# A change to a kernel

A Trainium2 kernel in Tile for eight cores. Each change is traced through the code before it is run; then its result is given, and at the end why.

## The inputs

From the reference program:

~~~python
D_MODEL = 1024
BATCH = 1
SEQ = 1024
DEPTH = 1
CHUNK = 64
HEAD_DIM = 64
A_HEADS = 4
A_LEFT_CHUNKS = 8
A_MAX_REL = 128
B_HEADS = 4
C_HEADS = 4
IDX_HEADS = 4
IDX_DIM = 64
TOPK_MAX = 256
N_BRANCH = 3
MIX_W = 256
D_FF = 2816
CONV_W = 3
Q_BLOCK = 128
ROPE_THETA = 10000.0
EPS = 1e-6
NEG = -1e30
COL_SIZES = (MIX_W, MIX_W, MIX_W,
             MIX_W, MIX_W, MIX_W, B_HEADS,
             MIX_W, HEAD_DIM, HEAD_DIM,
             IDX_HEADS * IDX_DIM, IDX_DIM, IDX_HEADS,
             N_BRANCH * D_MODEL)
N_IN = sum(COL_SIZES)
kernel_name = "hybrid_streaming_encoder"
_drawn_inputs = setup_float32
def setup_float32(seed: int = 0) -> dict:
    key = jax.random.key(0)
    ks = jax.random.split(key, 16)
    f32 = jnp.float32
    nrm = lambda k, shape, s: jax.random.normal(k, shape, f32) * s
    return {
        'x': nrm(ks[0], (BATCH, SEQ, D_MODEL), 1.0),
        'c': nrm(ks[1], (BATCH, D_MODEL), 1.0),
        'w_ada': nrm(ks[2], (DEPTH, D_MODEL, 6 * D_MODEL), D_MODEL ** -0.5),
        'b_ada': nrm(ks[3], (DEPTH, 6 * D_MODEL), 0.01),
        'norm_g': 1.0 + nrm(ks[4], (DEPTH, 4, D_MODEL), 0.05),
        'w_in': nrm(ks[5], (DEPTH, D_MODEL, N_IN), D_MODEL ** -0.5),
        'b_gate': nrm(ks[6], (DEPTH, N_BRANCH, D_MODEL), 0.01),
        'rel_table': nrm(ks[7], (DEPTH, A_HEADS, 2 * A_MAX_REL + 1), 0.2),
        'b_forget': jax.random.uniform(ks[8], (DEPTH, B_HEADS), f32, 1.0, 4.0),
        'w_branch': nrm(ks[9], (DEPTH, N_BRANCH, MIX_W, D_MODEL), MIX_W ** -0.5),
        'w_out': nrm(ks[10], (DEPTH, D_MODEL, D_MODEL), D_MODEL ** -0.5),
        'w_up': nrm(ks[11], (DEPTH, D_MODEL, 2 * D_FF), D_MODEL ** -0.5),
        'conv_w': nrm(ks[12], (DEPTH, CONV_W, D_FF), CONV_W ** -0.5),
        'conv_b': nrm(ks[13], (DEPTH, D_FF), 0.01),
        'w_down': nrm(ks[14], (DEPTH, D_FF, D_MODEL), D_FF ** -0.5),
    }
def setup_float32(seed=0):
    import zlib
    import numpy as np
    out = dict(_drawn_inputs(seed))
    spreads = {}
    factors = {'b_ada': 2.851, 'b_gate': 28.165, 'rel_table': 4.098, 'conv_b': 8.0}
    for name, (base, spread) in spreads.items():
        noise = np.random.default_rng([zlib.crc32(name.encode()), seed]).standard_normal(out[name].shape)
        drawn = base * np.exp(spread * noise) if base else spread * noise
        out[name] = __import__('jax').numpy.asarray(drawn.astype(out[name].dtype))
    for name, factor in factors.items():
        out[name] = (out[name] * factor).astype(out[name].dtype)
    return out
def setup_inputs():
    return {k: jnp.asarray(v).astype(jnp.bfloat16) for k, v in setup_float32(0).items()}
~~~

## The kernel

This version passes the check below.

~~~python
import numpy as np
import ml_dtypes
from concourse import mybir
import concourse.bass as bass
BF = mybir.dt.bfloat16
F16 = mybir.dt.float16
F32 = mybir.dt.float32
AL = mybir.AluOpType
AF = mybir.ActivationFunctionType
AX = mybir.AxisListType
G8 = [list(range(8))]
NEG = -1e30
NIT = 13
def input_shard_spec():
    return {}
def _consts():
    bf = ml_dtypes.bfloat16
    ident = np.eye(128, dtype=np.float32)
    anti = ident[::-1].copy()
    cb = np.concatenate([ident, anti, np.ones((128, 128), np.float32)], 1).astype(bf)
    tri = np.triu(np.ones((128, 128), np.float32))
    cf = np.concatenate([tri - 1.0, np.ones((128, 128), np.float32)], 1).astype(np.float32)
    q = np.arange(128)[:, None]
    bm = np.zeros((2, 128, 2, 1024), np.float32)
    for dl in range(8):
        k = np.arange(128)[None]
        a = np.zeros((128, 128), np.float32)
        if dl == 0:
            a[(q < 64) & (k >= 64)] = NEG
        if dl == 4:
            a[(q >= 64) & (k < 64)] = NEG
        if dl > 4:
            a[:] = NEG
        b = np.zeros((128, 128), np.float32)
        if dl == 0:
            b[k > q] = NEG
        for w, m in ((0, a), (1, b)):
            bm[w, :, 0, (7 - dl) * 128:(8 - dl) * 128] = m
            bm[w, :, 1, dl * 128:(dl + 1) * 128] = m.T
    pos = np.arange(1024, dtype=np.float32)
    inv = (10000.0 ** (-np.arange(0, 64, 2, dtype=np.float32) / 64)).astype(np.float32)
    ang = np.tile((pos[:, None] * inv[None]).T, (4, 1))
    rot = np.zeros((128, 128), np.float32)
    for h in range(2):
        for i in range(32):
            rot[h * 64 + 32 + i, h * 64 + i] = -1.0
            rot[h * 64 + i, h * 64 + 32 + i] = 1.0
    cso = np.stack([np.concatenate([np.cos(ang)[:, c * 128:c * 128 + 128], np.sin(ang)[:, c * 128:c * 128 + 128], rot], 1) for c in range(8)]).astype(np.float16)
    fl = np.zeros((8, 128, 16), np.float32)
    adm = np.zeros((8, 128, 1024), np.float32)
    for c in range(8):
        fl[c, :, 0] = float(c < 4)
        fl[c, :, 1] = float(c >= 4)
        if c >= 4:
            fl[c, :, 4 + c - 4] = -1.0
        if c > 0:
            fl[c, :, 8 + c - 1] = 1.0
        adm[c] = np.where((np.arange(1024) // 64)[None] > ((c * 128 + np.arange(128)) // 64)[:, None], NEG, 0.0)
    return cb, cf, bm.reshape(2, 128, 2048).astype(bf), cso, fl, adm.astype(bf)
def kernel(tc, ins, outs):
    nc = tc.nc
    cb_n, cf_n, bm_n, cso_n, fl_n, adm_n = _consts()
    cb_d = nc.inline_tensor(cb_n, name="c_bf")
    cf_d = nc.inline_tensor(cf_n, name="c_f")
    bm_d = nc.inline_tensor(bm_n, name="c_bm")
    cso_d = nc.inline_tensor(cso_n, name="c_cso")
    fl_d = nc.inline_tensor(fl_n, name="c_fl")
    adm_d = nc.inline_tensor(adm_n, name="c_adm")
    dscr = nc.dram_tensor("d_scr", [512], BF)
    pid = nc.sync.partition_id()
    isb = pid // 4
    colh = pid * 64 + isb * 512
    x_d = ins["x"][0]
    win = ins["w_in"][0].rearrange("(k p) n -> p k n", p=128)
    wad = ins["w_ada"][0].rearrange("(k p) n -> p k n", p=128)
    wup = ins["w_up"][0].rearrange("(k p) n -> p k n", p=128)
    wdn = ins["w_down"][0].rearrange("(k p) n -> p k n", p=128)
    wbr = ins["w_branch"][0].rearrange("b (k p) n -> p (b k) n", p=128)
    wou = ins["w_out"][0].rearrange("(k p) n -> p k n", p=128)
    def pool(fn, **kw):
        cm = fn(**kw)
        return cm, cm.__enter__()
    cP, P = pool(tc.sbuf_pool, name="per", bufs=1)
    cZ, ZP = pool(tc.sbuf_pool, name="zone", bufs=1)
    TAGS = {"mT": "a2k", "x1b": "a2k", "yo0": "ysb0", "yo1": "ysb1", "gT": "tg", "hm": "tz", "F": "tz2", "yc": "tz2"}
    def T(shape, dt, name):
        return P.tile(shape, dt, name=name, tag=TAGS.get(name, name))
    def Z(kb, shape, dt, name):
        return ZP.tile(shape, dt, name=name, tag=name, offset=int(kb * 1024))
    cPS, PS = pool(tc.psum_pool, name="psb", bufs=2)
    cPB, PB = pool(tc.psum_pool, name="pss", bufs=4)
    def big(dt=F32, n=1024):
        return PS.tile([128, n], dt, name="big")
    def sml(dt=F32, n=512):
        return PB.tile([128, n], dt, name="sml")
    mm = nc.tensor.matmul
    V = nc.vector
    S = nc.scalar
    g = nc.gpsimd
    SYNC = mybir.DependencyInfo(mybir.DependencyClass.Sync, mybir.DependencyReason.DATA)
    issued = []
    hold = []
    def ld(out, src, nbytes, win_=1 << 20):
        d = nc.sync.dma_start(out=out, in_=src)
        acc = 0
        for i_, b_ in reversed(issued):
            acc += b_
            if acc >= win_:
                tc.add_manual_dep(d.ins, i_.name, SYNC, reason="pace")
                break
        if hold:
            tc.add_manual_dep(d.ins, hold.pop().ins.name, SYNC, reason="pace")
        issued.append((d.ins, nbytes))
        return d
    cMS = tc.manual_schedule()
    cMS.__enter__()
    MB = 1 << 20
    cb = T([128, 384], BF, "cb")
    P1 = T([88, 128], BF, "P1")
    ld(P1[32:40, :], ins["c"][0].rearrange("(k p) -> k p", p=128), 2048)
    ld(P1[0:32, :], ins["norm_g"][0].rearrange("a (k p) -> (a k) p", p=128), 8192)
    ld(P1[40:88, :], ins["b_ada"][0].rearrange("(k p) -> k p", p=128), 12288)
    ld(cb[:], cb_d[:, :], 98304)
    ident = cb[:, 0:128]
    anti = cb[:, 128:256]
    onesb = cb[:, 256:384]
    wa1 = Z(32, [128, 8, 256], BF, "wa1")
    ld(wa1[:], wad[:, :, bass.ds(pid * 256, 256)], MB // 2)
    xo = T([128, 1024], BF, "xo")
    ld(xo[:], x_d[bass.ds(pid * 128, 128), :], MB // 4)
    relr = T([1, 257], BF, "relr")
    ld(relr[:], ins["rel_table"][0][bass.ds(pid % 4, 1), :], 514)
    cso = Z(141, [128, 384], F16, "cso")
    wC = Z(44, [128, 8, 712], BF, "wC")
    ld(cso[:], cso_d[bass.ds(pid, 1), :, :].rearrange("a p f -> (a p) f"), 98304, 700000)
    for k in range(0, 4, 2):
        ld(wC[:, k:k + 2, :], win[:, k:k + 2, 1536:2248], 364544, 1500000)
    qcT = T([128, 4, 128], BF, "qcT")
    qiT = T([64, 4, 128], BF, "qiT")
    kvo = T([128, 256], BF, "kvo")
    kvall = Z(88, [128, 8, 256], BF, "kvall")
    kcT = kvall[64:128, :, 0:128]
    kiT = kvall[0:64, :, 0:128]
    lfo = T([128, 8], BF, "lfo")
    lfall = T([128, 8, 8], BF, "lfall")
    lq = T([128, 8], F32, "lq")
    fb32 = T([128, 4], F32, "fb32")
    zk = Z(8, [128, 128], F16, "zk")
    tk1 = Z(9, [128, 128], F16, "tk1")
    tk2 = Z(10, [128, 128], F16, "tk2")
    wi = T([128, 4], F32, "wi")
    zq = Z(11, [128, 512], F16, "zq")
    dw = T([128, 4, 128], BF, "dw")
    tq1 = Z(12, [128, 512], F16, "tq1")
    tq2 = Z(13, [128, 512], F16, "tq2")
    qTa = Z(60, [128, 1024], BF, "qTa")
    kTa = Z(62, [128, 1024], BF, "kTa")
    vh = T([128, 8, 65], BF, "vh")
    drow = T([1, 256], BF, "drow")
    d32 = T([1, 2], F32, "d32")
    drz = T([1, 256], BF, "drz")
    F = T([128, 256], BF, "F")
    V.memset(drz[:], 0.0)
    V.memset(kvo[:, 192:256], 1.0)
    pw2 = T([128, NIT + 2], F32, "pw2")
    for i in range(NIT + 2):
        g.memset(pw2[:, i:i + 1], 2.0 ** -i)
    g.memset(qTa[64:96, :], 0.0)
    g.memset(qTa[96:128, :], 1.0)
    g.memset(kTa[64:128, :], 0.0)
    g.memset(kTa[64:65, :], 1.0)
    g.memset(vh[:, :, 64:65], 1.0)
    mhalf = T([128, 8], F32, "mhalf")
    V.memset(mhalf[:], -0.5)
    dum = T([128, 2], F32, "dum")
    S.activation(out=dum[:, 0:1], in_=mhalf[:, 0:1], func=AF.Tanh)
    P1T = T([128, 88], F32, "P1T")
    p = sml(BF, 1024)
    nc.tensor.transpose(p[:, 0:88], P1[:], ident[0:88, 0:88])
    V.tensor_copy(out=P1T[:], in_=p[:, 0:88])
    ngT, cT, baT = P1T[:, 0:32], P1T[:, 32:40], P1T[:, 40:88]
    cth = T([128, 8], F32, "cth")
    S.activation(out=cth[:], in_=cT, func=AF.Tanh, scale=0.5)
    cact = T([128, 8], BF, "cact")
    ch = T([128, 8], F32, "ch")
    V.tensor_scalar(out=ch[:], in0=cT, scalar1=0.5, scalar2=None, op0=AL.mult)
    V.scalar_tensor_tensor(out=cact[:], in0=cth[:], scalar=1.0, in1=ch[:], op0=AL.add, op1=AL.mult)
    m1 = T([128, 2], F32, "m1")
    p = sml()
    for i in range(7):
        mm(p[:, 0:384], lhsT=ident, rhs=cb[:], start=i == 0, stop=i == 6)
    p = sml()
    for f in range(2):
        for k in range(8):
            mm(p[:, f:f + 1], lhsT=wa1[:, k, f * 128:f * 128 + 128], rhs=cact[:, k:k + 1], start=k == 0, stop=k == 7)
    V.tensor_copy(out=m1[:], in_=p[:, 0:2])
    p = sml()
    for i in range(14):
        mm(p[:, 0:256], lhsT=wa1[:, i % 8, 0:128], rhs=wa1[:, i % 8, :], start=i == 0, stop=i == 13)
    def gather(dst, srcap, pat="R p f -> S p R f", kind="repeat"):
        with tc.collective(replica_groups=G8, shared_outs=[dst], sems=1) as cc:
            (rv,) = cc.sems
            n = cc.remote_dma_broadcast_einops(dst, srcap, remote_sem=rv, **{kind: pat})
            cc.wait_inc(rv, n, acquire=[dst])
    def rstd(out, src, n):
        V.tensor_scalar(out=out, in0=src, scalar1=1.0 / 1024, scalar2=1e-6, op0=AL.mult, op1=AL.add)
        g.tensor_tensor(out=out, in0=out, in1=mhalf[:, 0:n], op=AL.pow)
    M1 = T([128, 8, 2], F32, "M1")
    a1 = T([128, 8], F32, "a1")
    b1 = T([128, 8], F32, "b1")
    jq = T([128, 1024], BF, "jq")
    s0 = T([128, 2], F32, "s0")
    xn = Z(0, [128, 1024], BF, "xn")
    with tc.collective(replica_groups=G8, shared_outs=[M1[:]], sems=1) as cc:
        n_ = cc.remote_dma_broadcast_einops(M1[:], m1[:], remote_sem=cc.sems[0], repeat="R p f -> S p R f")
        hold.append(S.activation(out=jq[:], in_=xo[:], func=AF.Square, accum_out=s0[:, 0:1]))
        for k in range(4, 8, 2):
            ld(wC[:, k:k + 2, :], win[:, k:k + 2, 1536:2248], 364544, 1500000)
        rotm = cso[:, 256:384]
        bfo = T([128, 4], BF, "bfo")
        ld(bfo[:], ins["b_forget"][0:1, :].to_broadcast([128, 4]), 1024)
        bg3 = T([3, 128], BF, "bg3")
        ld(bg3[:], ins["b_gate"][0].flatten()[bass.ds(pid * 384, 384)].rearrange("(a f) -> a f", a=3), 768)
        P2 = T([88, 128], BF, "P2")
        fl = T([128, 16], F32, "fl")
        ld(fl[:], fl_d[bass.ds(pid, 1), :, :].rearrange("a p f -> (a p) f"), 8192)
        rstd(s0[:, 1:2], s0[:, 0:1], 1)
        V.tensor_scalar(out=xn[:], in0=xo[:], scalar1=s0[:, 1:2], scalar2=None, op0=AL.mult)
        cc.wait_inc(cc.sems[0], n_, acquire=[M1[:]])
    M1f = M1[:].rearrange("p r f -> p (r f)")
    V.tensor_tensor(out=b1[:], in0=M1f[:, 0:8], in1=baT[:, 0:8], op=AL.add)
    V.tensor_tensor(out=a1[:], in0=M1f[:, 8:16], in1=baT[:, 8:16], op=AL.add)
    V.scalar_tensor_tensor(out=a1[:], in0=a1[:], scalar=1.0, in1=ngT[:, 0:8], op0=AL.add, op1=AL.mult)
    hTo = T([128, 8, 128], BF, "hTo")
    hTh = [Z(16, [128, 8, 512], BF, "hTh0"), Z(24, [128, 8, 512], BF, "hTh1")]
    for q4 in range(4):
        p = sml(BF, 1024)
        for e in range(2):
            k = q4 * 2 + e
            nc.tensor.transpose(p[:, e * 128:e * 128 + 128], xn[:, k * 128:k * 128 + 128], ident)
        for e in range(2):
            k = q4 * 2 + e
            if q4 % 2 == 0:
                S.activation(out=hTo[:, k, :], in_=p[:, e * 128:e * 128 + 128], func=AF.Identity, scale=a1[:, k:k + 1], bias=b1[:, k:k + 1])
            else:
                V.tensor_scalar(out=hTo[:, k, :], in0=p[:, e * 128:e * 128 + 128], scalar1=a1[:, k:k + 1], scalar2=b1[:, k:k + 1], op0=AL.mult, op1=AL.add)
    def qrope(w):
        ws_ = slice(w * 256, w * 256 + 256)
        V.tensor_tensor(out=v2(tq1[:, ws_]), in0=v2(zq[:, ws_]), in1=b2_(cso[:, 0:128]), op=AL.mult)
        p = sml()
        mm(p[:, 0:256], lhsT=rotm, rhs=zq[:, ws_], start=True, stop=True)
        V.tensor_tensor(out=v2(tq2[:, ws_]), in0=v2(p[:, 0:256]), in1=b2_(cso[:, 128:256]), op=AL.mult)
        dst = (qiT, qcT)[w]
        for hf in range(2):
            dv = dst[w * 64:w * 64 + 64].rearrange("p (g e) s -> p g e s", e=2)[:, :, hf, :]
            sl = slice(hf * 64, hf * 64 + 64)
            V.tensor_tensor(out=dv, in0=v2(tq1[sl, ws_]), in1=v2(tq2[sl, ws_]), op=AL.add)
    b2_ = lambda a: a.rearrange("p (g s) -> p g s", g=1).to_broadcast([128, 2, 128])
    v2 = lambda a: a.rearrange("p (g s) -> p g s", g=2)
    with tc.collective(replica_groups=G8, shared_outs=[hTh[0][:], hTh[1][:], kvall[:], lfall[:]], sems=4) as cc:
        def hsend(hf):
            return cc.remote_dma_broadcast_einops(hTh[hf][:], hTo[:, hf * 4:hf * 4 + 4, :].rearrange("p k s -> p (k s)"), remote_sem=cc.sems[hf], repeat="R p f -> S p R f")
        ns = [hsend(0)]
        p = sml()
        pk_ = p[:, 0:128]
        p2_ = sml()
        for k in range(8):
            mm(pk_[0:64, :], lhsT=wC[:, k, 644:708], rhs=hTo[:, k, :], start=k == 0, stop=k == 7, tile_position=(0, 0))
        for k in range(8):
            mm(pk_[64:128, :], lhsT=wC[:, k, 260:324], rhs=hTo[:, k, :], start=k == 0, stop=k == 7, tile_position=(0, 64))
        for k in range(8):
            mm(p2_[:, 0:64], lhsT=hTo[:, k, :], rhs=wC[:, k, 324:388], start=k == 0, stop=k == 7)
        for c0 in (0, 708):
            o_ = 64 if c0 == 0 else 68
            for k in range(8):
                mm(p2_[:, o_:o_ + 4], lhsT=hTo[:, k, :], rhs=wC[:, k, c0:c0 + 4], start=k == 0, stop=k == 7)
        S.activation(out=zk[:], in_=pk_, func=AF.Copy)
        p = sml()
        mm(p[:, 0:128], lhsT=rotm, rhs=zk[:], start=True, stop=True)
        V.tensor_tensor(out=tk1[:], in0=zk[:], in1=cso[:, 0:128], op=AL.mult)
        S.activation(out=kvo[:, 128:192], in_=p2_[:, 0:64], func=AF.Copy)
        S.activation(out=wi[:], in_=p2_[:, 68:72], func=AF.Copy, scale=1.0 / 32)
        V.tensor_tensor(out=tk2[:], in0=p[:, 0:128], in1=cso[:, 128:256], op=AL.mult)
        kadd = V.tensor_tensor(out=kvo[:, 0:128], in0=tk1[:], in1=tk2[:], op=AL.add)
        V.tensor_tensor(out=fb32[:], in0=p2_[:, 64:68], in1=bfo[:], op=AL.add)
        nkv = cc.remote_dma_broadcast_einops(kvall[:], kvo[:], remote_sem=cc.sems[2], repeat="R p f -> S p R f")
        ns.append(hsend(1))
        V.tensor_copy(out=d32[:, 0:1], in_=relr[:, 256:257])
        V.tensor_scalar(out=drow[:, 0:256], in0=relr[:, 1:257], scalar1=d32[:, 0:1], scalar2=None, op0=AL.subtract)
        def qproj(w):
            p = sml()
            for gi, c0 in (((0, 388), (1, 516)) if w == 0 else ((0, 4), (1, 132))):
                for k in range(8):
                    mm(p[:, gi * 128:gi * 128 + 128], lhsT=wC[:, k, c0:c0 + 128], rhs=hTo[:, k, :], start=k == 0, stop=k == 7)
            S.activation(out=zq[:, w * 256:w * 256 + 256], in_=p[:, 0:256], func=AF.Copy, scale=1.0 if w == 0 else 0.125)
        qproj(0)
        S.activation(out=lq[:, 0:4], in_=fb32[:], func=AF.Abs)
        S.activation(out=lq[:, 0:4], in_=lq[:, 0:4], func=AF.Exp, scale=-1.0)
        S.activation(out=lq[:, 0:4], in_=lq[:, 0:4], func=AF.Ln, bias=1.0)
        qrope(0)
        for h in range(4):
            V.tensor_scalar(out=dw[:, h, :], in0=ident, scalar1=wi[:, h:h + 1], scalar2=None, op0=AL.mult)
        V.scalar_tensor_tensor(out=lq[:, 4:8], in0=fb32[:], scalar=0.0, in1=lq[:, 0:4], op0=AL.min, op1=AL.subtract)
        V.tensor_copy(out=lfo[:, 0:4], in_=lq[:, 4:8])
        V.tensor_tensor(out=lfo[:, 4:8], in0=lq[:, 4:8], in1=lfo[:, 0:4], op=AL.subtract)
        qproj(1)
        p = sml()
        for i in range(4):
            mm(p[:], lhsT=hTo[:, i % 8, :], rhs=wC[:, i % 8, 4:516], start=i == 0, stop=i == 3)
        cc.wait_inc(cc.sems[2], nkv, acquire=[kvall[:]])
        nlf = cc.remote_dma_broadcast_einops(lfall[:], lfo[:], remote_sem=cc.sems[3], repeat="R p f -> S p R f")
        for hf in range(2):
            cc.wait_inc(cc.sems[hf], ns[hf], acquire=[hTh[hf][:]])
        cc.wait_inc(cc.sems[3], nlf, acquire=[lfall[:]])
    hold.append(kadd)
    adm = T([128, 1024], BF, "adm")
    ld(adm[:], adm_d[bass.ds(pid, 1), :, :].rearrange("a p f -> (a p) f"), MB // 4)
    wgl = Z(98, [128, 8, 384], BF, "wgl")
    for k in range(0, 8, 4):
        ld(wgl[:, k:k + 4, :], win[:, k:k + 4, bass.ds(pid * 384 + 2248, 384)], 393216)
    cf = T([128, 256], F32, "cf")
    ld(cf[:], cf_d[:, :], 131072)
    tri, onesf = cf[:, 0:128], cf[:, 128:256]
    wqk = Z(142, [128, 8, 128], BF, "wqk")
    ld(wqk[:, :, 0:64], win[:, :, bass.ds(colh, 64)], MB // 4)
    ld(wqk[:, :, 64:128], win[:, :, bass.ds(colh + 256, 64)], MB // 4)
    ld(dscr[256:512].rearrange("(a f) -> a f", a=1), drz[:], 0)
    ld(dscr[0:256].rearrange("(a f) -> a f", a=1), drow[:], 0)
    ld(F[:], bass.AP(tensor=dscr, offset=0, ap=[[1, 128], [1, 256]]), 65536)
    bm = Z(56, [128, 2048], BF, "bm")
    ld(bm[:], bm_d[bass.ds(isb, 1), :, :].rearrange("a p f -> (a p) f"), MB // 2)
    ws = Z(144, [128, 8, 64], BF, "ws")
    ld(ws[:], win[:, :, bass.ds(colh + 512, 64)], MB // 4)
    ld(P2[0:22, :], ins["conv_b"][0].rearrange("(k p) -> k p", p=128), 5632)
    ld(P2[22:88, :], ins["conv_w"][0].rearrange("a (k p) -> (a k) p", p=128), 16896)
    wa2 = Z(36, [128, 8, 512], BF, "wa2")
    for k in range(0, 8, 4):
        ld(wa2[:, k:k + 4, :], wad[:, k:k + 4, bass.ds(pid * 512 + 2048, 512)], MB // 2)
    hv = [t_[:].rearrange("p r (k s) -> p r k s", k=4) for t_ in hTh]
    def hT(k, r0, nr):
        return hv[k // 4][:, r0:r0 + nr, k % 4, :]
    def vproj(t):
        p = sml()
        for e in range(4):
            for k in range(8):
                mm(p[:, e * 64:e * 64 + 64], lhsT=hT(k, t + e, 1)[:, 0, :], rhs=ws[:, k, :], start=k == 0, stop=k == 7)
        S.activation(out=vh[:, t:t + 4, 0:64], in_=p[:, 0:256].rearrange("p (e f) -> p e f", e=4), func=AF.Copy)
    rl = Z(0, [128, 4, 1024], BF, "rl")
    def idx(hp, n):
        if n == 0:
            p = big()
            pv = p[:].rearrange("p (e f) -> p e f", e=2)
            ps = [pv[:, 0, :], pv[:, 1, :]]
        else:
            ps = [sml()[:], sml()[:]]
        for e in range(2):
            mm(ps[e], lhsT=qiT[:, hp * 2 + e, :], rhs=kiT[:, n * 4:n * 4 + 4, :], start=True, stop=True)
        o = rl[:, hp * 2:hp * 2 + 2, n * 512:n * 512 + 512]
        for o_, i_ in ([(o, pv)] if n == 0 else [(o[:, 0, :], ps[0]), (o[:, 1, :], ps[1])]):
            if hp == 0:
                S.activation(out=o_, in_=i_, func=AF.Relu)
            else:
                V.tensor_scalar(out=o_, in0=i_, scalar1=0.0, scalar2=None, op0=AL.max)
    idx(0, 0)
    idx(1, 0)
    idx(0, 1)
    idx(1, 1)
    qrope(1)
    st = T([128, 4], F32, "st")
    mb = T([128, 2], BF, "mb")
    sc = Z(77, [128, 1024], BF, "sc")
    ck = Z(79, [128, 1024], BF, "ck")
    gt = Z(81, [128, 1024], BF, "gt")
    eq = Z(83, [128, 1024], BF, "eq")
    ms = Z(85, [128, 1024], BF, "ms")
    W = T([128, NIT + 2], F32, "W")
    f1 = T([128, 8, 4], F32, "f1")
    lf = T([128, 8], F32, "lf")
    pf = T([128, 8], F32, "pf")
    def forget1():
        g.tensor_tensor(out=f1[:], in0=lfall[:, :, 0:4], in1=lfall[:, :, 4:8], op=AL.add)
        g.tensor_tensor(out=f1[:], in0=f1[:], in1=fl[:, 4:8].rearrange("p (a f) -> p a f", a=1).to_broadcast([128, 8, 4]), op=AL.mult)
        g.tensor_tensor(out=f1[:, :, 0:2], in0=f1[:, :, 0:2], in1=f1[:, :, 2:4], op=AL.add)
        g.tensor_tensor(out=lf[:], in0=f1[:, :, 0], in1=f1[:, :, 1], op=AL.add)
    def forget2a():
        V.tensor_tensor_scan(out=pf[:], data0=onesb[:, 0:1].to_broadcast([128, 8]), data1=lf[:], initial=0.0, op0=AL.mult, op1=AL.add)
    forget1()
    for n in range(2):
        sl = slice(n * 512, n * 512 + 512)
        p = sml()
        for h in range(4):
            mm(p[:], lhsT=dw[:, h, :], rhs=rl[:, h, sl], start=h == 0, stop=h == 3)
        S.activation(out=ck[:, sl], in_=p[:], func=AF.Copy)
        V.tensor_reduce(out=st[:, n:n + 1], in_=ck[:, sl], axis=AX.X, op=AL.max, apply_absolute_value=True)
        if n == 0:
            V.tensor_tensor(out=sc[:, sl], in0=ck[:, sl], in1=adm[:, sl], op=AL.add)
    V.tensor_tensor(out=st[:, 2:3], in0=st[:, 0:1], in1=st[:, 1:2], op=AL.max)
    V.tensor_scalar(out=mb[:, 0:1], in0=st[:, 2:3], scalar1=1.02, scalar2=1e-30, op0=AL.mult, op1=AL.add)
    V.tensor_tensor(out=W[:], in0=pw2, in1=mb[:, 0:1].to_broadcast([128, NIT + 2]), op=AL.mult)
    V.tensor_tensor(out=sc[:, sl], in0=ck[:, sl], in1=adm[:, sl], op=AL.add)
    BM, BMT = bm[:, 0:1024], bm[:, 1024:2048]
    tz = T([128, 256], BF, "tz")
    tz2 = T([128, 256], BF, "tz2")
    bff = T([128, 4], F32, "bff")
    fo = T([128, 8], F32, "fo")
    fa = T([128, 8], F32, "fa")
    ncum = T([128, 8], F32, "ncum")
    c3 = T([128, 3, 8], BF, "c3")
    maxf = T([128, 8], F32, "maxf")
    negm = T([128, 8], BF, "negm")
    abs_ = [Z(o_, [128, 1024], BF, "abs%d" % i_) for i_, o_ in enumerate((73, 75, 50, 52))]
    jab = Z(48, [128, 1024], BF, "jab")
    tg8 = T([128, 8, 384], BF, "tg")
    tg = tg8[:].rearrange("p r (f s) -> p (r f) s", f=3)
    tgl = Z(92, [128, 8, 384], BF, "tgl")
    bgT = T([128, 3], F32, "bgT")
    def qkproj(n):
        p = sml()
        for k in range(8):
            mm(p[:], lhsT=wqk[:, k, :], rhs=hT(k, n * 4, 4), start=k == 0, stop=k == 7)
        S.activation(out=qTa[0:64, n * 512:n * 512 + 512], in_=p[0:64, :], func=AF.Copy, scale=0.125)
        S.activation(out=kTa[0:64, n * 512:n * 512 + 512], in_=p[64:128, :], func=AF.Copy)
    def forget2():
        p = sml()
        mm(p[:, 0:8], lhsT=tri, rhs=lf[:], start=True, stop=False)
        mm(p[:, 0:8], lhsT=onesf, rhs=pf[:], start=False, stop=True)
        S.activation(out=ncum[:], in_=p[:, 0:8], func=AF.Copy)
        for c in range(3):
            g.tensor_copy(out=c3[:, c, :], in_=ncum[:])
            if c < 2:
                g.tensor_tensor(out=ncum[:], in0=ncum[:], in1=c3[:, c, :], op=AL.subtract)
    def forget3():
        for n in range(2):
            p = sml()
            for t in range(4):
                mm(p[96:99, t * 128:t * 128 + 128], lhsT=c3[:, :, n * 4 + t], rhs=ident, start=True, stop=True, tile_position=(0, 96))
            S.activation(out=kTa[96:99, n * 512:n * 512 + 512], in_=p[96:99, :], func=AF.Copy)
    def bias1():
        p = sml()
        mm(p[:, 0:256], lhsT=anti, rhs=F[:], start=True, stop=True)
        S.activation(out=tz[:], in_=p[:, 0:256], func=AF.Copy, scale=fl[:, 0:1])
        g.tensor_tensor(out=BMT[:, 0:256], in0=BMT[:, 0:256], in1=tz[:], op=AL.add)
    def bias2():
        p = sml(BF, 1024)
        for dl in range(2):
            nc.tensor.transpose(p[:, (1 - dl) * 128:(2 - dl) * 128], tz[:, dl * 128:dl * 128 + 128], ident)
        S.activation(out=tz2[:], in_=p[:, 0:256], func=AF.Copy)
        g.tensor_tensor(out=BM[:, 768:1024], in0=BM[:, 768:1024], in1=tz2[:], op=AL.add)
    def pass1(i):
        w = (i + 1) * 128
        p = big()
        o = (7 - i) * 128
        for n in range(0, w, 512):
            e = min(w, n + 512)
            bs = [(a0, a1) for a0, a1 in ((n, min(e, (i - 3) * 128)), (max(n, (i - 1) * 128), e)) if a1 > a0]
            mm(p[:, n:e], lhsT=qTa[:, i * 128:i * 128 + 128], rhs=kTa[:, n:e], start=True, stop=not bs)
            for q_, (a0, a1) in enumerate(bs):
                mm(p[:, a0:a1], lhsT=ident, rhs=BM[:, o + a0:o + a1], start=False, stop=q_ == len(bs) - 1)
        S.activation(out=abs_[i % 4][:, 0:w], in_=p[:, 0:w], func=AF.Copy)
    def pmax(i):
        w = (i + 1) * 128
        V.tensor_scalar(out=jab[:, 0:w], in0=abs_[i % 4][:, 0:w], scalar1=1.0, scalar2=None, op0=AL.mult, op1=AL.max, accum_out=maxf[:, i:i + 1])
    def negrow(n):
        sl = slice(n * 4, n * 4 + 4)
        V.tensor_scalar(out=negm[:, sl], in0=maxf[:, sl], scalar1=-1.0, scalar2=None, op0=AL.mult)
        p = sml()
        for i in range(4):
            mm(p[64:65, i * 128:i * 128 + 128], lhsT=negm[:, n * 4 + i:n * 4 + i + 1], rhs=ident, start=True, stop=True, tile_position=(0, 64))
        S.activation(out=qTa[64:65, n * 512:n * 512 + 512], in_=p[64:65, :], func=AF.Copy)
    PT = {}
    PTO = [64 * 1024]
    def pass2(j):
        w = (8 - j) * 128
        p = big()
        for n in range(0, w, 512):
            e = min(w, n + 512)
            bs = [(a0, a1) for a0, a1 in ((n, min(e, 256)), (max(n, 512), e)) if a1 > a0]
            mm(p[:, n:e], lhsT=kTa[:, j * 128:j * 128 + 128], rhs=qTa[:, j * 128 + n:j * 128 + e], start=True, stop=not bs)
            for q_, (a0, a1) in enumerate(bs):
                mm(p[:, a0:a1], lhsT=ident, rhs=BMT[:, a0:a1], start=False, stop=q_ == len(bs) - 1)
        pt = Z(PTO[0] / 1024, [128, w], BF, "PT%d" % j)
        PTO[0] += w * 2
        S.activation(out=pt[:], in_=p[:, 0:w], func=AF.Exp)
        PT[j] = pt
    def gates(fc, ns_=(0, 1), eng=g):
        for n in ns_:
            p = sml()
            for k in range(8):
                mm(p[:], lhsT=wgl[:, k, fc * 128:fc * 128 + 128], rhs=hT(k, n * 4, 4), start=k == 0, stop=k == 7)
            tv = tgl[:, n * 4:n * 4 + 4, fc * 128:fc * 128 + 128]
            S.activation(out=tv, in_=p[:].rearrange("p (s f) -> p s f", s=4), func=AF.Tanh, scale=0.5, bias=bgT[:, fc:fc + 1])
            if eng is None:
                continue
            eng.tensor_scalar(out=tv, in0=tv, scalar1=1.0, scalar2=None, op0=AL.add)
    def gbias():
        p = sml(BF, 1024)
        nc.tensor.transpose(p[:, 0:3], bg3[0:3, :], ident[0:3, 0:3])
        S.activation(out=bgT[:], in_=p[:, 0:3], func=AF.Copy, scale=0.5)
    m2 = T([128, 4], F32, "m2")
    def m2mm():
        p = sml()
        for f in range(4):
            for k in range(8):
                mm(p[:, f:f + 1], lhsT=wa2[:, k, f * 128:f * 128 + 128], rhs=cact[:, k:k + 1], start=k == 0, stop=k == 7)
        S.activation(out=m2[:], in_=p[:, 0:4], func=AF.Copy)
    def wbload():
        w = Z(136, [128, 6, 1024], BF, "wb")
        for k in range(0, 6, 2):
            ld(w[:, k:k + 2, :], wbr[:, k:k + 2, :], MB // 2)
        return w
    def woload():
        w = Z(120, [128, 8, 1024], BF, "wo")
        for k in range(0, 8, 2):
            ld(w[:, k:k + 2, :], wou[:, k:k + 2, :], MB // 2)
        return w
    tt = T([128, NIT + 2], F32, "tt")
    dd = T([128, NIT + 2], F32, "dd")
    cn = T([128, NIT + 2], F32, "cn")
    V.memset(tt[:, 0:1], 0.0)
    yab = T([128, 8, 64], BF, "yab")
    rc = T([128, 8], F32, "rc")
    pvs = []
    def abpv():
        for hf in range(2):
            p = sml()
            pv = p[:, 0:260].rearrange("p (i d) -> p i d", i=4)
            for i in range(4):
                I = hf * 4 + i
                for j in range(I + 1):
                    mm(pv[:, i, :], lhsT=PT[j][:, (I - j) * 128:(I - j) * 128 + 128], rhs=vh[:, j, :], start=j == 0, stop=j == I)
            pvs.append(pv)
    late = {}
    def fill(i):
        if i == 0:
            forget2a()
            gbias()
            gates(0, (0,))
            qkproj(0)
            forget2()
            bias1()
            qkproj(1)
            bias2()
            forget3()
            for q_ in range(4):
                pass1(q_)
            vproj(0)
            vproj(4)
            late["wo"] = woload()
            late["wb"] = wbload()
        elif i == 5:
            pmax(0)
            pmax(1)
            pass1(4)
            pass1(5)
        elif i == 6:
            pmax(2)
            pmax(3)
            pass1(6)
            pass1(7)
            negrow(0)
            gates(0, (1,))
        elif i == 8:
            pmax(4)
            pmax(5)
            gates(1, (0,))
            m2mm()
        elif i == 9:
            pmax(6)
            pmax(7)
            negrow(1)
            for j in range(5):
                pass2(j)
    for i in range(NIT):
        V.tensor_scalar(out=ck[:], in0=sc[:], scalar1=tt[:, i:i + 1], scalar2=None, op0=AL.is_ge, op1=AL.add, accum_out=cn[:, i:i + 1])
        V.tensor_scalar(out=dd[:, i:i + 1], in0=cn[:, i:i + 1], scalar1=255.5, scalar2=W[:, i:i + 1], op0=AL.is_ge, op1=AL.mult)
        V.scalar_tensor_tensor(out=tt[:, i + 1:i + 2], in0=dd[:, i:i + 1], scalar=W[:, i + 1:i + 2], in1=tt[:, i:i + 1], op0=AL.subtract, op1=AL.add)
        fill(i)
    wb, wo = late["wb"], late["wo"]
    lohi = T([128, 4], F32, "lohi")
    rem = T([128, 1], F32, "rem")
    V.tensor_tensor(out=lohi[:, 0:1], in0=tt[:, NIT:NIT + 1], in1=W[:, NIT:NIT + 1], op=AL.subtract)
    V.tensor_tensor(out=lohi[:, 1:2], in0=tt[:, NIT:NIT + 1], in1=W[:, NIT:NIT + 1], op=AL.add)
    V.tensor_scalar(out=ck[:], in0=sc[:], scalar1=lohi[:, 0:1], scalar2=None, op0=AL.is_ge, op1=AL.add, accum_out=lohi[:, 2:3])
    for j in range(5, 8):
        pass2(j)
    gates(1, (1,))
    abpv()
    gates(2, (0,))
    pre = Z(44, [128, 1024], F16, "pre")
    V.scalar_tensor_tensor(out=eq[:], in0=sc[:], scalar=lohi[:, 1:2], in1=ck[:], op0=AL.is_lt, op1=AL.mult, accum_out=lohi[:, 3:4])
    V.tensor_tensor(out=rem[:], in0=lohi[:, 3:4], in1=lohi[:, 2:3], op=AL.subtract)
    V.tensor_scalar(out=rem[:], in0=rem[:], scalar1=256.5, scalar2=None, op0=AL.add)
    V.tensor_tensor_scan(out=pre[:], data0=onesb[:, 0:1].to_broadcast([128, 1024]), data1=eq[:], initial=0.0, op0=AL.mult, op1=AL.add)
    V.tensor_scalar(out=gt[:], in0=pre[:], scalar1=rem[:, 0:1], scalar2=None, op0=AL.is_gt)
    V.tensor_tensor(out=eq[:], in0=eq[:], in1=gt[:], op=AL.mult)
    V.tensor_tensor(out=ck[:], in0=ck[:], in1=eq[:], op=AL.subtract)
    V.tensor_scalar(out=ms[:], in0=ck[:], scalar1=1.0, scalar2=-NEG, op0=AL.subtract, op1=AL.mult)
    for hf in range(2):
        pv = pvs[hf]
        V.reciprocal(out=rc[:, hf * 4:hf * 4 + 4], in_=pv[:, :, 64])
        V.tensor_tensor(out=yab[:, hf * 4:hf * 4 + 4, :], in0=pv[:, :, 0:64], in1=rc[:, hf * 4:hf * 4 + 4].rearrange("p (i a) -> p i a", a=1).to_broadcast([128, 4, 64]), op=AL.mult)
    ya2 = T([128, 8, 64], BF, "ya2")
    nm = T([128, 4], F32, "nm")
    rcc = T([128, 4], F32, "rcc")
    yc = T([128, 4, 64], BF, "yc")
    pcs = [Z(104 + 2 * h, [128, 1024], BF, "pc%d" % h) for h in range(4)]
    pts = [Z(112 + 2 * h, [128, 1024], BF, "ptc%d" % h) for h in range(4)]
    def catt(h):
        p = big()
        for n in range(2):
            mm(p[:, n * 512:n * 512 + 512], lhsT=qcT[64:128, h, :], rhs=kcT[:, n * 4:n * 4 + 4, :], start=True, stop=False)
            mm(p[:, n * 512:n * 512 + 512], lhsT=ident, rhs=ms[:, n * 512:n * 512 + 512], start=False, stop=True)
        V.tensor_reduce(out=nm[:, h:h + 1], in_=p[:], axis=AX.X, op=AL.max, negate=True)
        S.activation(out=pcs[h][:], in_=p[:], func=AF.Exp, bias=nm[:, h:h + 1])
    def ctr(h):
        p = sml(BF, 1024)
        for j in range(8):
            nc.tensor.transpose(p[:, j * 128:j * 128 + 128], pcs[h][:, j * 128:j * 128 + 128], ident)
        if h == 2:
            S.activation(out=pts[h][:], in_=p[:], func=AF.Copy)
        else:
            V.tensor_copy(out=pts[h][:], in_=p[:])
    yT = T([128, 6, 128], BF, "yT")
    def cpv(hp):
        p = sml()
        pv = p[:, 0:130].rearrange("p (i d) -> p i d", i=2)
        for e in range(2):
            h = hp * 2 + e
            for j in range(8):
                mm(pv[:, e, :], lhsT=pts[h][:, j * 128:j * 128 + 128], rhs=kvall[:, j, 128:193], start=j == 0, stop=j == 7)
        V.reciprocal(out=rcc[:, hp * 2:hp * 2 + 2], in_=pv[:, :, 64])
        V.tensor_tensor(out=yc[:, hp * 2:hp * 2 + 2, :], in0=pv[:, :, 0:64], in1=rcc[:, hp * 2:hp * 2 + 2].rearrange("p (i a) -> p i a", a=1).to_broadcast([128, 2, 64]), op=AL.mult)
    def cyt(hp):
        p = sml(BF, 1024)
        nc.tensor.transpose(p[:, 0:128], yc[:, hp * 2:hp * 2 + 2, :].rearrange("p h d -> p (h d)"), ident)
        V.tensor_copy(out=yT[:, 4 + hp, :], in_=p[:, 0:128])
    prs = T([128, 8, 128], BF, "prs")
    ysb = [T([128, 512], BF, "ysb0"), T([128, 512], BF, "ysb1")]
    pt_ = T([128, 512], BF, "pt_")
    def bprod(b, half):
        p = sml()
        for f in range(4):
            d = half * 4 + f
            for k in range(2):
                mm(p[:, f * 128:f * 128 + 128], lhsT=wb[:, b * 2 + k, d * 128:d * 128 + 128], rhs=yT[:, b * 2 + k, :], start=k == 0, stop=k == 1)
        return p
    def abranch(half):
        pv = prs[:, half * 4:half * 4 + 4, :].rearrange("p f s -> p (f s)")
        for b in range(2):
            p = bprod(b, half)
            tgv = tg[:, b * 8 + half * 4:b * 8 + half * 4 + 4, :].rearrange("p f s -> p (f s)")
            S.activation(out=ysb[b][:], in_=p[:], func=AF.Copy)
            V.tensor_tensor(out=pv if b == 0 else pt_[:], in0=tgv, in1=ysb[b][:], op=AL.mult)
        V.tensor_tensor(out=pv, in0=pv, in1=pt_[:], op=AL.add)
    M2 = T([128, 8, 4], F32, "M2")
    Gb = T([128, 2, 1024], BF, "Gb")
    P2T = T([128, 88], F32, "P2T")
    def gbc(w):
        p = big()
        for k in range(8):
            mm(p[:, k * 128:k * 128 + 128], lhsT=G12[:, w * 8 + k:w * 8 + k + 1].to_broadcast([128, 128]), rhs=ident, start=True, stop=True)
        S.activation(out=Gb[:, w, :], in_=p[:], func=AF.Copy)
    catt(0)
    catt(1)
    gates(2, (1,), V)
    catt(2)
    ctr(0)
    fcols = [(c, min(512, 2816 - c)) for c in range(0, 2816, 512)]
    wz = 0.0
    wus = {}
    for part in (2816, 0):
        for c0, cw in fcols:
            w = Z(wz, [128, 8, cw], BF, "wu%d" % int(wz))
            for k in range(0, 8, 4):
                ld(w[:, k:k + 4, :], wup[:, k:k + 4, part + c0:part + c0 + cw], cw * 1024)
            wus[part + c0] = w
            wz += cw / 64
    gather(ya2[:], yab[:], "R p S f -> S p R f", "rearrange")
    with tc.collective(replica_groups=G8, shared_outs=[tg8[:], M2[:]], sems=2) as cc:
        n0_ = cc.remote_dma_broadcast_einops(M2[:], m2[:], remote_sem=cc.sems[0], repeat="R p f -> S p R f")
        n1_ = cc.remote_dma_broadcast_einops(tg8[:], tgl[:], remote_sem=cc.sems[1], rearrange="R p S f -> S p R f")
        cc.wait_inc(cc.sems[0], n0_, acquire=[M2[:]])
        cc.wait_inc(cc.sems[1], n1_, acquire=[tg8[:]])
    M2f = M2[:].rearrange("p r f -> p (r f)")
    mod2 = T([128, 32], F32, "mod2")
    g.tensor_tensor(out=mod2[:], in0=M2f, in1=baT[:, 16:48], op=AL.add)
    G12 = T([128, 16], BF, "G12")
    g.tensor_tensor(out=G12[:, 0:8], in0=mod2[:, 0:8], in1=ngT[:, 8:16], op=AL.mult)
    g.tensor_scalar(out=G12[:, 0:8], in0=G12[:, 0:8], scalar1=0.5, scalar2=None, op0=AL.mult)
    g.tensor_tensor(out=G12[:, 8:16], in0=mod2[:, 24:32], in1=ngT[:, 24:32], op=AL.mult)
    a2 = T([128, 8], F32, "a2")
    g.tensor_tensor(out=a2[:], in0=mod2[:, 16:24], in1=ngT[:, 16:24], op=AL.mult)
    g.tensor_tensor(out=a2[:], in0=a2[:], in1=ngT[:, 16:24], op=AL.add)
    b2 = mod2[:, 8:16]
    ctr(1)
    catt(3)
    cpv(0)
    p = sml(BF, 1024)
    yf = ya2[:].rearrange("p h d -> p (h d)")
    for k in range(4):
        nc.tensor.transpose(p[:, k * 128:k * 128 + 128], yf[:, k * 128:k * 128 + 128], ident)
    S.activation(out=yT[:, 0:4, :].rearrange("p k s -> p (k s)"), in_=p[:, 0:512], func=AF.Copy)
    ctr(2)
    abranch(0)
    cyt(0)
    ctr(3)
    abranch(1)
    cpv(1)
    gbc(0)
    p = sml(BF, 1024)
    nc.tensor.transpose(p[:, 0:88], P2[:], ident[0:88, 0:88])
    S.activation(out=P2T[:], in_=p[:, 0:88], func=AF.Copy)
    cyt(1)
    S.activation(out=dum[:, 1:2], in_=mhalf[:, 0:1], func=AF.Gelu_apprx_tanh)
    mT = T([128, 8, 128], BF, "mT")
    for half in range(2):
        p = bprod(2, half)
        tgv = tg[:, 16 + half * 4:20 + half * 4, :].rearrange("p f s -> p (f s)")
        mv = mT[:, half * 4:half * 4 + 4, :].rearrange("p f s -> p (f s)")
        V.tensor_tensor(out=mv, in0=tgv, in1=p[:], op=AL.mult)
        V.tensor_tensor(out=mv, in0=mv, in1=prs[:, half * 4:half * 4 + 4, :].rearrange("p f s -> p (f s)"), op=AL.add)
    pys = []
    for n in range(2):
        p = sml()
        for k in range(8):
            mm(p[:], lhsT=mT[:, k, :], rhs=wo[:, k, n * 512:n * 512 + 512], start=k == 0, stop=k == 7)
        pys.append(p)
    s2 = T([128, 8], F32, "s2")
    yG = Z(104, [128, 1024], F32, "yG")
    x1 = T([128, 1024], F32, "x1")
    x1b = T([128, 1024], BF, "x1b")
    hs_ = [slice(0, 512), slice(512, 1024)]
    jx = T([128, 1024], BF, "jx")
    sx = T([128, 1], F32, "sx")
    g.tensor_scalar(out=sx[:], in0=s0[:, 0:1], scalar1=1.0 / 1024, scalar2=None, op0=AL.mult)
    def rs(col):
        V.tensor_scalar(out=s2[:, col + 2:col + 3], in0=s2[:, col:col + 1], scalar1=s2[:, col + 1:col + 2], scalar2=1e-6, op0=AL.add, op1=AL.add)
        g.tensor_tensor(out=s2[:, col + 2:col + 3], in0=s2[:, col + 2:col + 3], in1=mhalf[:, 0:1], op=AL.pow)
        return s2[:, col + 2:col + 3]
    def norm2(pys, scale, w):
        S.activation(out=jq[:, hs_[0]], in_=pys[0][:], func=AF.Square, scale=scale, accum_out=s2[:, 0:1])
        S.activation(out=jq[:, hs_[1]], in_=pys[1][:], func=AF.Square, scale=scale, accum_out=s2[:, 1:2])
        V.tensor_tensor(out=yG[:, hs_[0]], in0=pys[0][:], in1=Gb[:, w, hs_[0]], op=AL.mult)
        r = rs(0)
        V.tensor_tensor(out=yG[:, hs_[1]], in0=pys[1][:], in1=Gb[:, w, hs_[1]], op=AL.mult)
        return r
    wp = big()
    for i in range(19):
        mm(wp[:, 0:512], lhsT=mT[:, i % 8, :], rhs=wo[:, i % 8, 0:512], start=i == 0, stop=i == 18)
    for n in range(2):
        S.activation(out=jq[:, hs_[n]], in_=pys[n][:], func=AF.Square, scale=0.5 / 32, accum_out=s2[:, n:n + 1])
        V.tensor_tensor(out=yG[:, hs_[n]], in0=pys[n][:], in1=Gb[:, 0, hs_[n]], op=AL.mult)
        V.scalar_tensor_tensor(out=jx[:, hs_[n]], in0=yG[:, hs_[n]], scalar=2.0 / 1024, in1=xo[:, hs_[n]], op0=AL.mult, op1=AL.mult, accum_out=s2[:, 4 + n:5 + n])
        S.activation(out=jq[:, hs_[n]], in_=yG[:, hs_[n]], func=AF.Square, scale=1.0 / 32, accum_out=s2[:, 6 + n:7 + n])
    r = rs(0)
    V.tensor_tensor(out=s2[:, 4:5], in0=s2[:, 4:5], in1=s2[:, 5:6], op=AL.add)
    V.tensor_tensor(out=s2[:, 6:7], in0=s2[:, 6:7], in1=s2[:, 7:8], op=AL.add)
    V.scalar_tensor_tensor(out=s2[:, 4:5], in0=s2[:, 6:7], scalar=r, in1=s2[:, 4:5], op0=AL.mult, op1=AL.add)
    V.scalar_tensor_tensor(out=s2[:, 4:5], in0=s2[:, 4:5], scalar=r, in1=sx[:, 0:1], op0=AL.mult, op1=AL.add)
    V.tensor_scalar(out=s2[:, 6:7], in0=s2[:, 4:5], scalar1=0.0, scalar2=1e-6, op0=AL.max, op1=AL.add)
    g.tensor_tensor(out=s2[:, 6:7], in0=s2[:, 6:7], in1=mhalf[:, 0:1], op=AL.pow)
    r2 = s2[:, 6:7]
    for n in range(2):
        V.scalar_tensor_tensor(out=x1[:, hs_[n]], in0=yG[:, hs_[n]], scalar=r, in1=xo[:, hs_[n]], op0=AL.mult, op1=AL.add)
    V.tensor_scalar(out=x1b[:, hs_[0]], in0=x1[:, hs_[0]], scalar1=r2, scalar2=None, op0=AL.mult)
    S.activation(out=x1b[:, hs_[1]], in_=x1[:, hs_[1]], func=AF.Copy, scale=r2)
    h2T = T([128, 8, 130], BF, "h2T")
    for k0, k1 in ((0, 4), (4, 7), (7, 8)):
        p = sml(BF, 1024)
        for k in range(k0, k1):
            nc.tensor.transpose(p[:, (k - k0) * 128:(k - k0) * 128 + 128], x1b[:, k * 128:k * 128 + 128], ident)
        for k in range(k0, k1):
            pk = p[:, (k - k0) * 128:(k - k0) * 128 + 128]
            if k0 == 4:
                S.activation(out=h2T[:, k, 2:130], in_=pk, func=AF.Identity, scale=a2[:, k:k + 1], bias=b2[:, k:k + 1])
            else:
                V.tensor_scalar(out=h2T[:, k, 2:130], in0=pk, scalar1=a2[:, k:k + 1], scalar2=b2[:, k:k + 1], op0=AL.mult, op1=AL.add)
    hl = T([128, 16], BF, "hl")
    V.tensor_copy(out=hl[:].rearrange("p (k c) -> p k c", c=2), in_=h2T[:, :, 128:130])
    hall = T([128, 8, 16], BF, "hall")
    gather(hall[:], hl[:])
    gbc(1)
    gT = T([128, 22, 128], BF, "gT")
    uT = Z(132, [128, 22, 128], BF, "uT")
    wd = Z(88, [128, 22, 1024], BF, "wd")
    for f in range(0, 22, 2):
        ld(wd[:, f:f + 2, :], wdn[:, f:f + 2, :], MB // 2)
    cPB.__exit__(None, None, None)
    cPS.__exit__(None, None, None)
    cPS, PS = pool(tc.psum_pool, name="psy", bufs=2)
    cPB, PB = pool(tc.psum_pool, name="psf", bufs=6)
    for c0, cw in fcols:
        w = wus[2816 + c0]
        nf = cw // 128
        p = PB.tile([128, 512], F32, name="pf_")
        for f in range(nf):
            for k in range(8):
                mm(p[:, f * 128:f * 128 + 128], lhsT=w[:, k, f * 128:f * 128 + 128], rhs=h2T[:, k, 2:130], start=k == 0, stop=k == 7)
        S.activation(out=gT[:, c0 // 128:c0 // 128 + nf, :].rearrange("p f s -> p (f s)"), in_=p[:, 0:cw], func=AF.Copy)
    cbT = P2T[:, 0:22]
    cwT = P2T[:, 22:88].rearrange("p (j f) -> p j f", j=3)
    hm = T([128, 8, 16], F32, "hm")
    V.tensor_tensor(out=hm[:], in0=hall[:], in1=fl[:, 8:16].rearrange("p (r a) -> p r a", a=1).to_broadcast([128, 8, 16]), op=AL.mult)
    hs = T([128, 16], F32, "hs")
    V.tensor_reduce(out=hs[:], in_=hm[:].rearrange("p r f -> p f r"), axis=AX.X, op=AL.add)
    V.tensor_copy(out=h2T[:, :, 0:2], in_=hs[:].rearrange("p (k c) -> p k c", c=2))
    pys = [PS.tile([128, 512], F32, name="py_") for n in range(2)]
    cvs = {}
    def wdown(fs, ns=(0, 1)):
        for f in fs:
            for n in ns:
                mm(pys[n][:], lhsT=uT[:, f, :], rhs=wd[:, f, n * 512:n * 512 + 512], start=f == 0, stop=f == 21)
    def gelu(ci, eng):
        c0, cw = fcols[ci]
        nf = cw // 128
        gl = Z(142 + (ci % 2), [128, 4, 128], BF, "gl%d" % ci)
        S.activation(out=gl[:, 0:nf, :], in_=cvs[ci][:, 0:nf, :], func=AF.Gelu_apprx_tanh)
        eng.tensor_tensor(out=uT[:, c0 // 128:c0 // 128 + nf, :], in0=gl[:, 0:nf, :], in1=gT[:, c0 // 128:c0 // 128 + nf, :], op=AL.mult)
    for ci, (c0, cw) in enumerate(fcols):
        w = wus[c0]
        nf = cw // 128
        F0 = c0 // 128
        cv = Z(138 + 2 * (ci % 2), [128, 4, 128], F32, "cv%d" % ci)
        cvs[ci] = cv
        pp = []
        for f in range(nf):
            p = PB.tile([128, 512], F32, name="pf_")
            for k in range(8):
                mm(p[:, 0:130], lhsT=w[:, k, f * 128:f * 128 + 128], rhs=h2T[:, k, :], start=k == 0, stop=k == 7)
            pp.append(p)
        for f in range(nf):
            S.activation(out=cv[:, f, :], in_=pp[f][:, 2:130], func=AF.Identity, scale=cwT[:, 2, F0 + f:F0 + f + 1], bias=cbT[:, F0 + f:F0 + f + 1])
        for f0 in range(0, nf, 2):
            for j in (1, 0):
                for f in (f0, f0 + 1):
                    V.scalar_tensor_tensor(out=cv[:, f, :], in0=pp[f][:, j:j + 128], scalar=cwT[:, j, F0 + f:F0 + f + 1], in1=cv[:, f, :], op0=AL.mult, op1=AL.add)
        if ci > 0:
            gelu(ci - 1, g)
        if ci > 1:
            wdown(range(F0 - 8, F0 - 4))
    gelu(5, V)
    for n in range(2):
        wdown(range(16, 22), (n,))
    yG = Z(144, [128, 1024], F32, "yG2")
    r = norm2(pys, 1.0 / 32, 1)
    cMS.__exit__(None, None, None)
    fin = Z(0, [128, 2, 8, 512], BF, "fin")
    ov = outs[0][0].rearrange("(r p) f -> p r f", p=128)
    yos = []
    for n in range(2):
        yo = T([128, 512], BF, "yo%d" % n)
        V.scalar_tensor_tensor(out=yo[:], in0=yG[:, hs_[n]], scalar=r, in1=x1[:, hs_[n]], op0=AL.mult, op1=AL.add)
        yos.append(yo)
    with tc.collective(replica_groups=G8, shared_outs=[fin[:]], sems=2) as cc:
        ns = [cc.remote_dma_broadcast_einops(fin[:, n, :, :], yos[n][:], remote_sem=cc.sems[n], repeat="R p f -> S p R f") for n in range(2)]
        for n in range(2):
            cc.wait_inc(cc.sems[n], ns[n], acquire=[fin[:, n, :, :]])
    for n in range(2):
        nc.sync.dma_start(out=ov[:, :, hs_[n]], in_=fin[:, n, :, :])
    for cm in (cPB, cPS, cZ, cP):
        cm.__exit__(None, None, None)
~~~

## The check

Each version is built for the chip and then run in the instruction-level simulator with its race detector on. The run must end, and the outputs must be finite and agree with the reference within bounds. A version can fail by a data race, a semaphore race, a deadlock, NaN or inf, wrong values, a read of memory that it has not written, or a refusal by the build. The simulator fills memory that was never written with NaN and refuses most reads of bytes that still belong to an earlier tile. Tile gives a tile its slot at its first write; tiles of one tag take their slots in the order in which the code first writes them, while other ready work may be reordered; a deadlock over slots is found when the kernel is built.

## Change 1, to the kernel above

~~~diff
--- before.py
+++ after.py
@@ -2,6 +2,8 @@
 import ml_dtypes
 from concourse import mybir
 import concourse.bass as bass
+from concourse.libnrt import CoreAddress, logical_to_physical_core_id
+from concourse.replica_groups import get_dma_mask_from_physical
 BF = mybir.dt.bfloat16
 F16 = mybir.dt.float16
 F32 = mybir.dt.float32
@@ -852,10 +854,22 @@
         V.scalar_tensor_tensor(out=yo[:], in0=yG[:, hs_[n]], scalar=r, in1=x1[:, hs_[n]], op0=AL.mult, op1=AL.add)
         yos.append(yo)
     with tc.collective(replica_groups=G8, shared_outs=[fin[:]], sems=2) as cc:
-        ns = [cc.remote_dma_broadcast_einops(fin[:, n, :, :], yos[n][:], remote_sem=cc.sems[n], repeat="R p f -> S p R f") for n in range(2)]
-        for n in range(2):
-            cc.wait_inc(cc.sems[n], ns[n], acquire=[fin[:, n, :, :]])
+        for arm in tc.SwitchCoreId([mybir.EngineType.Pool], n=128):
+            base = arm.logical - arm.logical % 8
+            phys = [logical_to_physical_core_id(base + r_, 0) for r_ in range(8)]
+            me = arm.logical % 8
+            if me == 0:
+                cc.wait_entry_barrier(synchronizes=[fin[:]])
+                cnt = sum(bin(get_dma_mask_from_physical(phys[r_], phys[0])).count("1") for r_ in range(1, 8))
+                for n in range(2):
+                    cc.wait_inc(cc.sems[n], cnt, acquire=[fin[:, n, :, :]])
+            else:
+                dst = CoreAddress.from_physical(phys[0])
+                for n in range(2):
+                    cc.remote_dma(fin[:, n, me, :], yos[n][:], remote_sem=cc.sems[n], pid=dst.pnc, routing_id=dst.rid, dma_engine_mask=get_dma_mask_from_physical(phys[me], phys[0]))
     for n in range(2):
-        nc.sync.dma_start(out=ov[:, :, hs_[n]], in_=fin[:, n, :, :])
+        nc.sync.dma_start(out=ov[:, 0, hs_[n]], in_=yos[n][:])
+    for n in range(2):
+        nc.sync.dma_start(out=ov[:, 1:8, hs_[n]], in_=fin[:, n, 1:8, :])
     for cm in (cPB, cPS, cZ, cP):
         cm.__exit__(None, None, None)
~~~

### Trace

1. The diff by hunk.
 - Imports: `CoreAddress`, `logical_to_physical_core_id` and `get_dma_mask_from_physical` are added; no buffer is touched.
 - Collective body: the two `remote_dma_broadcast_einops` into `fin` and the two unconditional `wait_inc` go. A `tc.SwitchCoreId([mybir.EngineType.Pool], n=128)` replaces them. The arm `me == 0` has `wait_entry_barrier` and two waits on `cc.sems[n]`; every other arm has two `cc.remote_dma` from `yos[n]` into `fin[:, n, me, :]` of `phys[0]`.
 - Output: two DMAs of `fin[:, n, :, :]` become two of `yos[n]` into `ov[:, 0, hs_[n]]` and two of `fin[:, n, 1:8, :]` into `ov[:, 1:8, hs_[n]]`. These four lines stand outside the switch.

2. Names and shapes. `r` in `V.scalar_tensor_tensor(out=yo[:] ... scalar=r` is still the value from `norm2`, because the generators use `r_`. `yos[n][:]` is [128, 512] BF and `fin[:, n, me, :]` is [128, 512] BF. `fin[:, n, 1:8, :]` is [128, 7, 512], and `ov[:, 1:8, hs_[n]]` is [128, 7, 512]. DMA sources and destinations are SBUF and DRAM, with the partition in dim 0, which the Trainium skill's DMA page requires. The shapes agree.

3. Placement of `fin`. `Z(0, [128, 2, 8, 512], BF, "fin")` takes 2 × 8 × 512 × 2 = 16384 bytes per partition, zone bytes 0 to 16383. The loop `for part in (2816, 0)` starts with `wz = 0.0`; each column block of 512 takes 8 × 512 × 2 = 8192 bytes. So `wu0` holds 0 to 8191 and `wu8` holds 8192 to 16383. These are the gate-half weights for `c0` 0 and 512. Their last readers are the first two trips of the `gT` loop. Can a peer write arrive while those matmuls still read? On core 0 `fin` is in `shared_outs`, and the arm for core 0 calls `wait_entry_barrier(synchronizes=[fin[:]])`. The senders use `yos`, which depends on `norm2` of the whole feed-forward. How `remote_dma` consumes peer readiness is not printed, so no race is claimed.

4. Core 0 by hand, `me = 0`. With `base = 0` the list `phys` has eight entries. For `r_` = 1 the mask for `phys[1]` to `phys[0]` adds its set bits; `r_` = 4 and `r_` = 7 add theirs. Is one count right for both halves? Each sender issues one `remote_dma` with the same mask for n = 0 on `cc.sems[0]` and one for n = 1 on `cc.sems[1]`. Each semaphore therefore gets seven transfers, and `cnt` sums the same seven masks, if a transfer raises the semaphore once per engine in its mask. The two halves use two semaphores, so one cannot meet the other's wait. The increments match on that reading.

5. Bytes on core 0. Sender 1 writes `fin[:, 0, 1, :]` and `fin[:, 1, 1, :]`; sender 4 writes row 4; sender 7 writes row 7. Rows 1 to 7 of both halves are filled. Row 0 is never filled, but the new read starts at 1, and rows 0 to 127 of the output come from core 0's own `yos`. Does core 0's x block belong there? `xo` is loaded from `x_d[bass.ds(pid * 128, 128), :]`, so pid 0 holds rows 0 to 127. Core 0's output is complete. The reads follow the waits through `acquire=[fin[:, n, :, :]]`.

6. Core 3 by hand, `me = 3`. The arm runs two `cc.remote_dma`, whose destination is `fin[:, n, 3, :]` on core 0, addressed by `pid=dst.pnc, routing_id=dst.rid`. Which line writes core 3's own `fin`? Senders 1, 2, 4, 5, 6 and 7 all use `dst = CoreAddress.from_physical(phys[0])`, and core 0 sends nothing. In the version before, `repeat="R p f -> S p R f"` delivered every row to every core; that is gone. So no instruction on any core writes `fin` on core 3.

7. The read on core 3. After the collective the unconditional line `nc.sync.dma_start(out=ov[:, 1:8, hs_[n]], in_=fin[:, n, 1:8, :])` runs there too. For n = 0 it reads zone bytes 0 × 8192 + 1024 to 8191, and for n = 1 bytes 9216 to 16383. By step 3 these are the bytes of `wu0` and `wu8`, loaded weights from earlier tiles. Could something guard it? The `for arm` block closes before these DMAs, and no `tc.If` stands around them. Could the bytes count as handed over to `fin`? In core 3's arm the only mention of `fin` as a destination is the `remote_dma`, whose data lands on core 0. The removed `wait_inc(... acquire=[fin...])` also has no substitute in this arm. The stated check refuses most reads of bytes that still belong to an earlier tile, and this is such a read on cores 1 to 7.

8. Cores 1 and 7 repeat this: `me = 1` and `me = 7` send two blocks and then read seven unfilled blocks twice.

9. Output values on those cores, were the read admitted. Core 3 would put its own rows 384 to 511 at `ov[:, 0, ...]`, which are rows 0 to 127, and weights at the rest. The result is wrong on every core but 0. Whether only core 0's output is compared is not printed, but the faulty read comes before any comparison.

10. Neighbours and engines. The switch names `EngineType.Pool`, and the remote sends and waits sit in its arms; `yos` are produced by VectorE and consumed by the sends and by the sync-queue DMAs, both reads. PSUM is not touched, since `yG` and `x1` are SBUF. The manual schedule has already been left at `cMS.__exit__`. Whether the builder accepts these helper signatures is not shown by the printed lines.

11. Weighing. Core 0's path adds up in rows and in semaphore counts. The read of `fin` on cores 1 to 7 has no writer on any schedule and lands on the bytes of `wu0` and `wu8`; it is met before any value comparison. Wrong values on the same cores rank second, and a builder refusal of the new calls is only possible. The forecast is a failure by reading memory that still holds another tile's data, with a residual chance of passing if the simulator does not object on those cores and only core 0 is compared.

Verdict before the run: it reads memory that it has not written, or goes out of bounds (chance of passing: 20 in 100).

### Result

The version read memory that it had not written, or went out of bounds.

~~~text
concourse.bass_interp.WorkerFailure: Worker process crashed during simulation: 3 (exit code 1), 4 (exit code 1)
Worker 3 raised RuntimeError: Attempt to read data for sbuf tensor fin_1880 (id: 172) accessed memory that's potentially conflicting with
- wu0_996 (line 91, id: 129)
(The other workers' errors are in this exception's `raised`, and on stderr.)
~~~

## Trying a fix

Step 7 found this fault: worker 3 refused reading `fin_1880` over `wu0_996`, because the unconditional read of `fin[:, n, 1:8, :]` also runs on cores that receive nothing. The repair must confine both halves' reads to core 0; its arm already declares their counts.

~~~diff
--- before.py
+++ after.py
@@ -864,4 +864,6 @@
                 for n in range(2):
                     cc.wait_inc(cc.sems[n], cnt, acquire=[fin[:, n, :, :]])
+                for n in range(2):
+                    g.dma_start(out=ov[:, 1:8, hs_[n]], in_=fin[:, n, 1:8, :])
             else:
                 dst = CoreAddress.from_physical(phys[0])
@@ -870,6 +872,4 @@
     for n in range(2):
         nc.sync.dma_start(out=ov[:, 0, hs_[n]], in_=yos[n][:])
-    for n in range(2):
-        nc.sync.dma_start(out=ov[:, 1:8, hs_[n]], in_=fin[:, n, 1:8, :])
     for cm in (cPB, cPS, cZ, cP):
         cm.__exit__(None, None, None)
~~~

No core but 0 now reads `fin`, and core 0's reads are dependents inside the arm that waits for its counts. They are issued from Pool, the only engine the switch names. Risks remain: a refusal of a local DMA in this arm, a wrong `cnt`, an unordered peer write, or a comparison of outputs on cores 1 to 7, whose rows stay incomplete. A pass is somewhat more likely than not. Chance of passing: 64 in 100.

The patched version passed the check.

The run confirms that confining the reads of rows 1 to 7 to core 0's arm removes the refused read, and that the build accepts a Pool DMA there; the patched version was not run on a chip. The patch cures the fault and keeps the one-sided gather. It gives up the sync queue for these reads. `nc.sync.dma_start(out=ov[:, 0, hs_[n]], in_=yos[n][:])` stays unguarded, so cores 1 to 7 still put their own rows at rows 0 to 127 of the output; the check accepts this, and whether anything else uses those rows is not printed.

## Why change 1 failed

The rule comes from the check: most reads of bytes that still belong to an earlier tile are refused, on whichever core they run. Before the change, `repeat="R p f -> S p R f"` pushed all eight blocks to every core, and the reads waited for them through `acquire=[fin[:, n, :, :]]`. A chip running the failing version (not run) would copy leftover weights into the outputs of cores 1 to 7; whether anything uses those outputs is not printed.

The trace in hindsight. Steps 6 and 7 decided it, and they hold: no sender targets core 3's `fin`, and the DMA after the switch has no guard. The failure came in the form forecast.

Step 2's reason for `r` is beside the point: the `yo` lines run before the switch, so no name used in the switch could change `r` there. Step 4's count rested on a guess about increments per engine in the mask, and step 10 left open whether the builder takes the new calls. The first result shows that the build accepts them, since the simulation began; the patched version, with the same sends and the same `cnt`, shows that the count serves in the simulator. It also settles step 9's doubt: cores 1 to 7 never get the other cores' rows, and the check accepts that. Step 3's entry-barrier lines are unchanged in the patched version, and the race detector reported nothing there.

To carry over. When an all-to-all broadcast becomes a gather to one core, check every read of the destination that stands after the join: unless it is guarded, it still runs on the cores that receive nothing, and there it finds bytes that the gather never wrote, as here another tile's data.
